# A change to a kernel

A Trainium2 kernel in Tile for eight cores. Each change is traced through the code before it is run; then its result is given, and at the end why.

## The inputs

From the reference program:

~~~python
D_MODEL = 1024
BATCH = 1
SEQ = 256
DEPTH = 2
N_MIXERS = 2
N_CONV_LAYERS = (DEPTH + 1) // 2
N_POOL_LAYERS = DEPTH // 2
CONV_WIDTH = 3
POOL_WINDOWS = (2, 4, 8, 16)
N_POOL_GROUPS = len(POOL_WINDOWS)
POOL_GROUP_W = D_MODEL // N_POOL_GROUPS
N_KEYS = 128
N_EXPERTS = N_KEYS * N_KEYS
PEER_HEADS = 8
PEER_TOPK = 16
D_QUERY = 256
D_HALF = D_QUERY // 2
TOK_CHUNK = 128
N_MOD = 6
EPS = 1e-6
kernel_name = "hybrid_shortconv_pool_peer_adaln"
_drawn_inputs = setup_float32
def setup_float32(seed: int = 0) -> dict:
    key = jax.random.key(0)
    ks = jax.random.split(key, 20)
    D = D_MODEL
    nrm = lambda k, shape, s: jax.random.normal(k, shape, jnp.float32) * s
    inv = D ** -0.5
    return {
        "x": nrm(ks[0], (BATCH, SEQ, D), 1.0),
        "c": nrm(ks[1], (BATCH, D), 1.0),
        "norm1_g": 1.0 + nrm(ks[2], (DEPTH, D), 0.05),
        "norm2_g": 1.0 + nrm(ks[3], (DEPTH, D), 0.05),
        "w_mod": nrm(ks[4], (DEPTH, D, N_MOD * D), 0.5 * inv),
        "b_mod": nrm(ks[5], (DEPTH, N_MOD * D), 0.02),
        "conv_w_in": nrm(ks[6], (N_CONV_LAYERS, D, 3 * D), inv),
        "conv_w": nrm(ks[7], (N_CONV_LAYERS, CONV_WIDTH, D), CONV_WIDTH ** -0.5),
        "conv_w_out": nrm(ks[8], (N_CONV_LAYERS, D, D), inv),
        "pool_w_in": nrm(ks[9], (N_POOL_LAYERS, D, D), inv),
        "pool_w_grp": nrm(ks[10], (N_POOL_LAYERS, N_POOL_GROUPS, POOL_GROUP_W, POOL_GROUP_W), POOL_GROUP_W ** -0.5),
        "pool_scale": 1.0 + nrm(ks[11], (N_POOL_LAYERS, D), 0.1),
        "pool_w_out": nrm(ks[12], (N_POOL_LAYERS, D, D), inv),
        "peer_w_q": nrm(ks[13], (DEPTH, D, PEER_HEADS * D_QUERY), inv),
        "peer_k1": nrm(ks[14], (DEPTH, N_KEYS, D_HALF), D_HALF ** -0.5),
        "peer_k2": nrm(ks[15], (DEPTH, N_KEYS, D_HALF), D_HALF ** -0.5),
        "peer_u": nrm(ks[16], (DEPTH, N_EXPERTS, D), inv),
        "peer_v": nrm(ks[17], (DEPTH, N_EXPERTS, D), 0.5),
        "final_g": 1.0 + nrm(ks[18], (D,), 0.05),
    }
def setup_float32(seed=0):
    import zlib
    import numpy as np
    out = dict(_drawn_inputs(seed))
    spreads = {}
    factors = {}
    for name, (base, spread) in spreads.items():
        noise = np.random.default_rng([zlib.crc32(name.encode()), seed]).standard_normal(out[name].shape)
        drawn = base * np.exp(spread * noise) if base else spread * noise
        out[name] = __import__('jax').numpy.asarray(drawn.astype(out[name].dtype))
    for name, factor in factors.items():
        out[name] = (out[name] * factor).astype(out[name].dtype)
    return out
def setup_inputs():
    return {k: jnp.asarray(v).astype(jnp.bfloat16) for k, v in setup_float32(0).items()}
~~~

## The kernel

This version passes the check below. Parts that the changes do not touch are left out, as marked.

~~~python
import contextlib
import numpy as np
import concourse.bass as bass
from concourse import mybir
BF = mybir.dt.bfloat16
F32 = mybir.dt.float32
I32 = mybir.dt.int32
ACT = mybir.ActivationFunctionType
OP = mybir.AluOpType
AX = mybir.AxisListType
ENG = mybir.EngineType
GROUPS = [list(range(8))]
# ... lines 13 to 19 stand in the diff
    return {
        "conv_w": (None, None, ALL),
        "conv_w_out": (None, None, ALL),
        "pool_w_in": (None, None, ALL),
        "pool_w_out": (None, None, ALL),
        "peer_w_q": (None, None, ALL),
        "peer_u": (None, ALL, None),
        "peer_v": (None, ALL, None),
    }
def kernel(tc, ins, outs):
    nc = tc.nc
    out = outs[0]
    pid = nc.sync.partition_id()
    cnt = np.zeros((8, 128, 260), np.float32)
    for r in range(8):
        g = r // 2
        cnt[r, :, 0:256] = 1.0 / np.minimum(np.arange(256) + 1, WINDOWS[g])
        for s in range(4):
            cnt[r, :, 256 + s] = 1.0 if s <= g else 0.0
    cnt_dram = nc.inline_tensor(cnt, name="pool_cnt")
    with contextlib.ExitStack() as es:
        W = es.enter_context(tc.sbuf_pool(name="w", bufs=1))
        PU = es.enter_context(tc.psum_pool(name="pu", bufs=2))
        PT = es.enter_context(tc.psum_pool(name="pt", bufs=2))
        PV = es.enter_context(tc.psum_pool(name="pv", bufs=2))
        PS = es.enter_context(tc.psum_pool(name="ps", bufs=2))
        es.enter_context(tc.manual_schedule())
        def T(shape, dt, name, tag=None, bufs=1):
            return W.tile(shape, dt, name=name, tag=tag or name, bufs=bufs)
        loads = []
        def dep(a, b):
            tc.add_manual_dep(a.ins, b.ins.name, mybir.DependencyInfo(mybir.DependencyClass.Sync, mybir.DependencyReason.DATA), reason="throttle")
        def load(dst, src, after=None):
            i = nc.sync.dma_start(out=dst, in_=src)
            if len(loads) >= IN_FLIGHT:
                dep(i, loads[-IN_FLIGHT])
            if after is not None:
                dep(i, after)
            loads.append(i)
            return i
        warm = T([128, 1], F32, "warm")
        nc.vector.memset(warm[:], 0.0)
        nc.scalar.activation(warm[:], warm[:], ACT.Gelu)
        rowa = T([104, 128], BF, "rowa")
        nc.scalar.dma_start(out=rowa[96:104, :], in_=ins["c"][:, :].rearrange("o (k p) -> (o k) p", p=128))
        nc.scalar.dma_start(out=rowa[0:96, :], in_=ins["b_mod"][:, :].rearrange("l (k p) -> (l k) p", p=128))
        xin = T([128, 2, 1024], BF, "xin", tag="grecv0")
        x_src = ins["x"][0, :, :].rearrange("(i p) d -> p i d", p=128)
        wm_src = [ins["w_mod"][l, :, :].rearrange("(k p) n -> p k n", p=128) for l in range(2)]
        wma = T([128, 8, 256], BF, "wma", tag="wp")
        load(xin[:, 0, :], x_src[:, 0, :])
        load(xin[:, 1, :], x_src[:, 1, :])
# ... lines 72 to 88 stand in the diff
        nc.gpsimd.iota(idx_n[:], pattern=[[0, 2], [1, 128]], base=0, channel_multiplier=0)
        idx_c = T([128, NCAND], I32, "idx_c")
        off = 0
        for lo, hi, n in BLOCKS:
            m = (hi - lo) * n
            nc.gpsimd.iota(idx_c[:, off:off + m].rearrange("p (a b) -> p a b", b=n), pattern=[[16, hi - lo], [1, n]], base=16 * lo, channel_multiplier=0)
# ... lines 95 to 100 stand in the diff
                inc = cc.remote_dma_broadcast_einops(every[:], mine[:], remote_sem=recv, repeat=pattern)
                cc.wait_inc(recv, inc, acquire=[every[:]])
        def alltoall(dst, src, pattern="R p S f -> S p R f"):
            with tc.collective(replica_groups=GROUPS, shared_outs=[dst[:]], sems=1) as cc:
# ... lines 105 to 122 stand in the diff
        nc.vector.tensor_copy(ca[:], pca[:])
        th = T([128, 8], F32, "th")
        nc.scalar.activation(th[:], ca[:, 96:104], ACT.Tanh, scale=0.5)
        nc.vector.tensor_scalar(th[:], th[:], 0.5, 0.5, op0=OP.mult, op1=OP.add)
        cact = T([128, 8], BF, "cact")
        nc.vector.tensor_tensor(cact[:], th[:], ca[:, 96:104], OP.mult)
        def gemv(wm, n, name):
            ps = PS.tile([128, n], F32, name="pmod", tag="s")
            for j in range(n):
# ... lines 132 to 162 stand in the diff
            src = ins["peer_w_q"][l, :, :].rearrange("(k p) n -> p k n", p=128)
            for k in range(0, 8, 4):
                load(wq[:, k:k + 4, :], src[:, k:k + 4, :])
            load(kin[:, 0, :], ins["peer_k1"][l, :, :])
            load(kin[:, 1, :], ins["peer_k2"][l, :, :])
            return wq, kin
        uT = [T([128, 16, 8, 128], BF, f"uT{l}") for l in range(2)]
# ... lines 170 to 176 stand in the diff
                vv[l] = T([128, 16, 1024], BF, f"vv{l}", tag="vv")
            load(vv[l][:, n, :], ins["peer_v"][l, n * 128:(n + 1) * 128, :])
        def flip(l, n, eng="act"):
            pt = PT.tile([128, 8, 128], BF, name="pt", tag="pt")
            for k in range(8):
                nc.tensor.transpose(pt[:, k, :], un[l][n][:, k * 128:(k + 1) * 128], ident[:])
            if eng == "act":
                nc.scalar.copy(uT[l][:, n], pt[:])
            else:
                nc.vector.tensor_copy(uT[l][:, n], pt[:])
        q0 = load_q(0)
        for n in range(6):
            load_u(0, n)
        for n in range(6, 16):
            load_u(0, n)
            load_v(0, n - 6)
        for n in range(10, 16):
            load_v(0, n)
        def scale_col(dst, m, g0):
            nc.vector.tensor_scalar(dst, m, 1.0, None, op0=OP.add)
            nc.vector.tensor_tensor(dst, dst, cb[:, g0:g0 + 8], OP.mult)
        pcb = PS.tile([128, 51], BF, name="pcb", tag="s")
        nc.tensor.transpose(pcb[:], rowb[:], ident[0:51, 0:51])
        cb = T([128, 51], F32, "cb")
        nc.vector.tensor_copy(cb[:], pcb[:])
        ma = T([128, 16], F32, "ma")
        nc.vector.tensor_tensor(ma[:], mod0a[:].rearrange("p r j -> p (r j)"), ca[:, 0:16], OP.add)
        A0 = T([128, 8], F32, "A0")
        scale_col(A0[:], ma[:, 8:16], 0)
        h0 = T([128, 8, 256], BF, "h0", tag="grecv1")
        for q in range(2):
            pt = PT.tile([128, 4, 256], BF, name="pt", tag="pt")
            for k in range(4):
                for i in range(2):
                    nc.tensor.transpose(pt[:, k, i * 128:(i + 1) * 128], xn[:, i, (4 * q + k) * 128:(4 * q + k + 1) * 128], ident[:])
            for k in range(4):
                kk = 4 * q + k
                if k % 2 == 0:
                    nc.vector.tensor_scalar(h0[:, kk, :], pt[:, k, :], A0[:, kk:kk + 1], ma[:, kk:kk + 1], op0=OP.mult, op1=OP.add)
                else:
# ... lines 217 to 223 stand in the diff
        nc.scalar.copy(cg[:], pcu[:, 0, :])
        v = T([128, 272], F32, "v", tag="f1")
        nc.vector.memset(v[:, 0:2], 0.0)
        nc.vector.tensor_tensor(v[:, 2:258], cg[:], pcu[:, 1, :], OP.mult)
        cv = T([128, 272], F32, "cv", tag="f2")
        nc.vector.tensor_scalar(cv[:, 0:256], v[:, 0:256], cb[:, 48:49], None, op0=OP.mult)
        nc.vector.scalar_tensor_tensor(cv[:, 0:256], v[:, 1:257], cb[:, 49:50], cv[:, 0:256], op0=OP.mult, op1=OP.add)
        nc.vector.scalar_tensor_tensor(cv[:, 0:256], v[:, 2:258], cb[:, 50:51], cv[:, 0:256], op0=OP.mult, op1=OP.add)
        gs = T([128, 256], BF, "gs")
        nc.vector.tensor_tensor(gs[:], cv[:, 0:256], pb[:], OP.mult)
        ga = T([128, 8, 256], BF, "ga", tag="gsend1")
        gather(ga, gs)
        px = PS.tile([128, 8, 32], BF, name="px", tag="s")
        for k in range(8):
# ... lines 238 to 244 stand in the diff
            n = x.shape[-1]
            tmp = T([128, 8, n], F32, "addg", tag=f"addg{n}")
            nc.vector.tensor_tensor(tmp[:], y, bc(gate, n), OP.mult)
            nc.vector.tensor_tensor(x, x, tmp[:], OP.add)
        def columns_out(w, a, gate, l, fill=None):
            py = PU.tile([128, 256], F32, name="py", tag="u")
            for k in range(8):
                nc.tensor.matmul(py[:], w[:, k, :], a[:, k, :], start=k == 0, stop=k == 7)
            ys = T([128, 8, 32], BF, f"ys{l}", tag="ys")
            nc.vector.tensor_copy(ys[:], py[:].rearrange("p (r t) -> p r t", r=8))
            yr = T([128, 8, 32], BF, f"yr{l}", tag="yr")
            alltoall(yr, ys)
            if fill:
# ... lines 258 to 263 stand in the diff
            nc.scalar.activation(sq[:], xr[:], ACT.Square)
            ps = PS.tile([128, 32], F32, name="pn", tag="s")
# ... lines 266 to 272 stand in the diff
            else:
                nc.vector.tensor_tensor(xa[:], xa[:], rb, OP.mult)
                nc.vector.tensor_tensor(dst, xa[:], bc(b, 32), OP.add)
        mb = T([128, 32], F32, "mb")
        nc.vector.tensor_tensor(mb[:], mod0b[:].rearrange("p r j -> p (r j)"), ca[:, 16:48], OP.add)
        A02 = T([128, 8], F32, "A02")
        scale_col(A02[:], mb[:, 16:24], 16)
        def fold_keys(l, wq, kin):
            pk = PS.tile([128, 2, 128], BF, name="pk", tag="s")
            for s in range(2):
                nc.tensor.transpose(pk[:, s, :], kin[:, s, :], ident[:])
            kT = T([128, 2, 128], BF, f"kT{l}", tag="kT")
            nc.scalar.copy(kT[:], pk[:])
            wp = T([128, 8, 2, 128], BF, f"wp{l}", tag="wp")
            wqT = []
            for s in range(2):
                wqT.append(T([128, 8, 128], BF, f"wqT{l}{s}", tag=("po0", "grecv1")[s]))
                pq = PT.tile([128, 8, 128], BF, name="pq", tag="pt")
                for k in range(8):
                    nc.tensor.transpose(pq[:, k, :], wq[:, k, s * 128:(s + 1) * 128], ident[:])
                nc.scalar.copy(wqT[s][:], pq[:])
                yield wp
            for s in range(2):
                for h in range(2):
                    pw = PT.tile([128, 4, 128], F32, name="pw", tag="pt")
                    for k in range(4):
                        nc.tensor.matmul(pw[:, k, :], wqT[s][:, 4 * h + k, :], kT[:, s, :], start=True, stop=True)
                    nc.scalar.copy(wp[:, 4 * h:4 * h + 4, s, :], pw[:])
                yield wp
        class Half:
            def __init__(self, l, i):
                self.l, self.i = l, i
            def R(self, shape, dt, name):
                return T(shape, dt, f"{name}{self.l}{self.i}", tag=f"{name}{self.i}")
            def scores(self, hT, wp):
                self.ps = PS.tile([128, 2, 128], F32, name="sc", tag="s")
                for k in range(8):
                    nc.tensor.matmul(self.ps[:], hT[:].rearrange("p r (j i) k -> p i (r j) k", i=2)[:, self.i, :, k], wp[:, k], start=k == 0, stop=k == 7)
            def top_keys(self):
                R = self.R
                sp = R([128, 2, 128], I32, "sp")
                nc.vector.scalar_tensor_tensor(sp[:], self.ps[:].bitcast(I32), -128, idx_n[:], op0=OP.bitwise_and, op1=OP.bitwise_or)
                spf = sp[:].bitcast(F32)
                v16 = self.v16 = R([128, 2, 16], F32, "v16")
                tmp = R([128, 2, 128], F32, "tmp")
                for s in range(2):
                    nc.vector.max(v16[:, s, 0:8], spf[:, s, :])
                for s in range(2):
                    nc.vector.match_replace(tmp[:, s, :], v16[:, s, 0:8], spf[:, s, :], -3.0e38)
                for s in range(2):
                    nc.vector.max(v16[:, s, 8:16], tmp[:, s, :])
            def top_pairs(self):
                R, v16 = self.R, self.v16
                cand = R([128, NCAND], F32, "cand")
                off = 0
                for lo, hi, n in BLOCKS:
                    m = (hi - lo) * n
                    nc.vector.tensor_tensor(cand[:, off:off + m].rearrange("p (a b) -> p a b", b=n),
                                            v16[:, 0, lo:hi].unsqueeze(2).to_broadcast([128, hi - lo, n]),
                                            v16[:, 1, 0:n].unsqueeze(1).to_broadcast([128, hi - lo, n]), OP.add)
                    off += m
                cp = R([128, NCAND], I32, "cp")
                nc.vector.scalar_tensor_tensor(cp[:], cand[:].bitcast(I32), -256, idx_c[:], op0=OP.bitwise_and, op1=OP.bitwise_or)
                cpf = cp[:].bitcast(F32)
                s16 = self.s16 = R([128, 16], F32, "s16")
                ctmp = R([128, NCAND], F32, "ctmp")
                nc.vector.max(s16[:, 0:8], cpf)
                nc.vector.match_replace(ctmp[:], s16[:, 0:8], cpf, -3.0e38)
                ii = R([128, 2, 16], I32, "ii")
                nc.vector.tensor_scalar(ii[:], v16[:].bitcast(I32), 127, None, op0=OP.bitwise_and)
                nc.vector.max(s16[:, 8:16], ctmp[:])
                self.idx = R([128, 2, 16], BF, "idx")
                nc.vector.tensor_copy(self.idx[:], ii[:])
                dd = R([128, 16], F32, "dd")
                nc.vector.tensor_scalar(dd[:], s16[:], s16[:, 0:1], 0.5, op0=OP.subtract, op1=OP.mult)
                self.tt = R([128, 16], F32, "tt")
                nc.scalar.activation(self.tt[:], dd[:], ACT.Tanh)
            def choices(self):
                R, s16, tt = self.R, self.s16, self.tt
                ab = R([128, 2, 16], I32, "ab")
                nc.vector.tensor_scalar(ab[:, 0, :], s16[:].bitcast(I32), 255, 4, op0=OP.bitwise_and, op1=OP.logical_shift_right)
                nc.vector.tensor_scalar(ab[:, 1, :], s16[:].bitcast(I32), 15, None, op0=OP.bitwise_and)
# ... lines 355 to 358 left out
                nc.vector.tensor_scalar(den[:], tt[:], -1.0, 1.0, op0=OP.mult, op1=OP.add)
                for s in range(2):
                    nc.vector.tensor_tensor(oh[:, s], oh[:, s], self.idx[:, s, :].unsqueeze(1).to_broadcast([128, 16, 16]), OP.mult)
                nc.vector.reciprocal(den[:], den[:])
                pk = R([128, 16, 3], BF, "pk")
                with nc.allow_low_precision("indices up to 127 are exact in bf16"):
                    nc.vector.tensor_reduce(pk[:].rearrange("p k q -> p q k")[:, 0:2, :], oh[:], AX.X, OP.add)
                ex = R([128, 16], F32, "ex")
                zz = R([128, 1], F32, "zz")
                nc.vector.scalar_tensor_tensor(ex[:], tt[:], 1.0, den[:], op0=OP.add, op1=OP.mult, accum_out=zz[:])
                nc.vector.reciprocal(zz[:], zz[:])
                nc.vector.tensor_scalar(pk[:, :, 2], ex[:], zz[:, 0:1], None, op0=OP.mult)
# ... lines 371 to 375 left out
            def listed(self):
                pl = PS.tile([128, 3, 16], F32, name="pl", tag="s")
                for q in range(3):
                    nc.tensor.matmul(pl[:, q, :], self.tk[:, :, :, q].rearrange("j h k -> j (h k)"), ident[0:16, 0:16], start=True, stop=True)
                self.sel = T([128, 3, 16], BF, "sel", tag=f"sel{self.i}")
                nc.vector.tensor_copy(self.sel[:], pl[:])
                self.gsend = T([128, 8, 16, 16], BF, "gsend", tag=f"gsend{self.i}")
            def one_hots(self, c):
                def cols8(q):
                    return self.sel[:, q, 8 * c:8 * c + 8].unsqueeze(1).to_broadcast([128, 128, 8])
                oa = T([128, 128, 8], BF, "oa", bufs=2)
                ob = T([128, 128, 8], BF, "ob", bufs=2)
                nc.vector.tensor_tensor(oa[:], iota_r[:], cols8(0), OP.is_equal)
                nc.vector.tensor_tensor(ob[:], iota_r[:], cols8(1), OP.is_equal)
                nc.vector.tensor_tensor(oa[:], oa[:], cols8(2), OP.mult)
                self.oab = oa, ob
            def gates(self, c):
                oa, ob = self.oab
                for q in range(2):
                    pg = PT.tile([128, 4, 128], F32, name="pg", tag="pt")
                    for j in range(4):
                        nc.tensor.matmul(pg[:, j, :], ob[:, :, 4 * q + j], oa[:, :, 4 * q + j], start=True, stop=True)
                    jj = 8 * c + 4 * q
                    nc.scalar.copy(self.gsend[:, :, :, jj:jj + 4], pg[:].rearrange("p j (s e) -> p s e j", s=8))
                if c == 1:
                    self.grecv = T([128, 8, 16, 16], BF, f"grecv{self.l}{self.i}", tag=f"grecv{self.i}")
                    alltoall(self.grecv, self.gsend, "R p S e j -> S p R e j")
            def gated(self, act, q):
                if q == 0:
                    self.a = T([128, 16, 8, 16], BF, f"am{self.l}{self.i}", tag=f"gsend{self.i}")
                    self.po = T([128, 8, 8, 16], BF, f"po{self.l}{self.i}", tag=f"po{self.i}")
                av = act[:].rearrange("p e i (r j) -> p e i r j", r=8)[:, :, self.i]
                gv = self.grecv[:].rearrange("p r e j -> p e r j")
                e = 4 * q
                nc.vector.tensor_tensor(self.a[:, e:e + 4], av[:, e:e + 4], gv[:, e:e + 4], OP.mult)
            def values(self, d):
                l, i = self.l, self.i
                if d % 4 == 0:
                    self.pv = PV.tile([128, 4, 8, 16], F32, name="pv", tag="pv")
                for e in range(16):
                    nc.tensor.matmul(self.pv[:, d % 4], vv[l][:, e, d * 128:(d + 1) * 128], self.a[:, e], start=e == 0, stop=e == 15)
                if d % 4 == 3:
                    nc.scalar.copy(self.po[:, :, d - 3:d + 1, :], self.pv[:].rearrange("p d r j -> p r d j"))
                if d == 7:
                    self.rv = T([128, 8, 8, 16], BF, f"rv{l}{i}", tag=f"rv{i}")
                    alltoall(self.rv, self.po, "R p S k t -> S p R k t")
            def collect(self, gate):
                pr = PS.tile([128, 8, 16], F32, name="pr", tag="s")
                for r in range(8):
                    nc.tensor.matmul(pr[:], ident[:], self.rv[:, r], start=r == 0, stop=r == 7)
                add_gated(pr[:], gate, xr[:].rearrange("p k (j i) -> p i k j", i=2)[:, self.i])
        def peer(l, wp, a2, b2, g2, flips, places, in_values, tail, before):
            hm = T([128, 32, 8], BF, f"hm{l}", tag="hm")
# ... lines 429 to 434 stand in the diff
            for i in range(2):
                h[i].scores(hT, wp)
            act = T([128, 16, 2, 128], BF, f"act{l}", tag="act")
            hv = hT[:].rearrange("p r (j i) k -> p i (r j) k", i=2)
            steps = [
                h[0].top_keys, h[0].top_pairs, h[0].choices, h[1].top_keys,
                h[0].listed, lambda: h[0].one_hots(0), lambda: h[0].gates(0), lambda: h[0].one_hots(1), lambda: h[0].gates(1),
                h[1].top_pairs, h[1].choices, lambda: h[0].gated(act, 0), lambda: h[0].gated(act, 1), lambda: h[0].gated(act, 2), lambda: h[0].gated(act, 3),
                h[1].listed, lambda: h[1].one_hots(0), lambda: h[1].gates(0), lambda: h[1].one_hots(1), lambda: h[1].gates(1),
            ]
            pu = None
            n = 0
            for e in range(16):
                if e in flips:
                    for x in flips[e]:
                        flip(l, x)
                if e % 2 == 0:
                    pu = PU.tile([128, 2, 256], F32, name="pu", tag="u")
                for k in range(8):
                    nc.tensor.matmul(pu[:, e % 2, :], uT[l][:, e, k, :], hv[:, :, :, k], start=k == 0, stop=k == 7)
                if e % 2 == 1:
                    nc.scalar.activation(act[:, e - 1:e + 1].rearrange("p e i t -> p e (i t)"), pu[:], ACT.Gelu)
                while n < len(steps) and n < len(places) and places[n] <= e:
                    steps[n]()
                    n += 1
            for d in range(8):
                while n < len(steps) and places[n] <= 16 + d:
                    steps[n]()
                    n += 1
                h[0].values(d)
            for q in range(4):
                h[1].gated(act, q)
            for d in range(8):
                h[1].values(d)
                if d == 3:
                    h[0].collect(g2)
                if d in in_values:
                    in_values[d]()
            if tail:
                tail()
            h[1].collect(g2)
# ... lines 476 to 485 stand in the diff
            load(pwi[:], ins["pool_w_in"][0, :, :].rearrange("(k p) n -> p k n", p=128))
# ... lines 487 to 496 stand in the diff
            scale_col(A1[:, 0, :], m1[:, 8:16], 8)
            scale_col(A1[:, 1, :], m1[:, 32:40], 24)
        def layer1_fold():
# ... lines 500 to 506 stand in the diff
                for x in range(8):
                    gi, o = 4 * hh + x // 2, x % 2
                    nc.tensor.transpose(pg[:, x, :], grp[:, gi // 2, gi % 2, o * 128:(o + 1) * 128], ident[:])
                nc.scalar.copy(gT[:, 4 * hh:4 * hh + 4].rearrange("p a o n -> p (a o) n"), pg[:])
            for hh in range(2):
                pm = PT.tile([128, 4, 128], F32, name="pm", tag="pt")
                for x in range(4):
                    gi = 4 * hh + x
                    for o in range(2):
                        nc.tensor.matmul(pm[:, x, :], gT[:, gi, o, :], pwo[:, 2 * (gi // 2) + o, :], start=o == 0, stop=o == 1)
                nc.scalar.copy(mcol[:, 4 * hh:4 * hh + 4, :], pm[:])
# ... lines 518 to 535 stand in the diff
        h1 = T([128, 32, 8], BF, "h1", tag="hm")
# ... lines 537 to 544 stand in the diff
        wins = [T([128, 272], F32, f"win{s}", tag=f"f{s % 2}") for s in range(2)]
        up = T([128, 272], F32, "up", tag="f2")
        for t in (up, *wins):
            nc.gpsimd.memset(t[:, 0:16], 0.0)
        nc.vector.tensor_copy(up[:, 16:272], pup[:])
        src = up
        for s in range(4):
            dst = wins[s % 2]
            n = 1 << s
            nc.vector.scalar_tensor_tensor(dst[:, 16:272], src[:, 16 - n:272 - n], cnt_sb[:, 256 + s:257 + s], src[:, 16:272], op0=OP.mult, op1=OP.add)
            src = dst
        nc.vector.tensor_tensor(src[:, 16:272], src[:, 16:272], cnt_sb[:, 0:256], OP.mult)
        pooled = T([128, 256], BF, "pooled", tag="gs")
# ... lines 558 to 570 stand in the diff
        for k in range(8):
            j, b = k // 2, k % 2
            nc.tensor.transpose(pf[32 * j:32 * j + 32, b * 128:(b + 1) * 128], fin[:, k, :], ident[:])
        fo = T([128, 256], BF, "fo", tag="gs")
        nc.vector.tensor_copy(fo[:], pf[:])
        fall = T([128, 8, 256], BF, "fall", tag="hT")
        gather(fall, fo)
        for j in range(4):
            eng = nc.sync if j % 2 == 0 else nc.scalar
            eng.dma_start(out=out[0, :, j * 256:(j + 1) * 256].rearrange("(r t) f -> t r f", r=8), in_=fall[32 * j:32 * j + 32])
~~~

## The check

Each version is built for the chip and then run in the instruction-level simulator with its race detector on. The run must end, and the outputs must be finite and agree with the reference within bounds. A version can fail by a data race, a semaphore race, a deadlock, NaN or inf, wrong values, a read of memory that it has not written, or a refusal by the build. The simulator fills memory that was never written with NaN and refuses most reads of bytes that still belong to an earlier tile. Tile gives a tile its slot at its first write; tiles of one tag take their slots in the order in which the code first writes them, while other ready work may be reordered; a deadlock over slots is found when the kernel is built.

## Change 1, to the kernel above

~~~diff
--- before.py
+++ after.py
@@ -13,7 +13,7 @@
 ALL = ("core_a", "core_b", "hbm")
 EPS = 1e-6
 WINDOWS = (2, 4, 8, 16)
-IN_FLIGHT = 4
+IN_FLIGHT = 3
 BLOCKS = ((0, 2, 16), (2, 8, 5), (8, 16, 1))
 NCAND = sum((hi - lo) * n for lo, hi, n in BLOCKS)
 def input_shard_spec():
@@ -72,17 +72,14 @@
         for k in range(0, 8, 4):
             wma_in = load(wma[:, k:k + 4, :], wm_src[0][:, k:k + 4, bass.ds(pid * 256, 256)])
         rowb = T([51, 128], BF, "rowb")
-        nc.scalar.dma_start(out=rowb[0:16, :], in_=ins["norm1_g"][:, :].rearrange("l (k p) -> (l k) p", p=128))
-        nc.scalar.dma_start(out=rowb[16:32, :], in_=ins["norm2_g"][:, :].rearrange("l (k p) -> (l k) p", p=128))
-        nc.scalar.dma_start(out=rowb[32:40, :], in_=ins["final_g"][:].rearrange("(k p) -> k p", p=128))
-        nc.scalar.dma_start(out=rowb[40:48, :], in_=ins["pool_scale"][:, :].rearrange("o (k p) -> (o k) p", p=128))
-        nc.scalar.dma_start(out=rowb[48:51, :], in_=ins["conv_w"][0, :, :])
         ident = T([128, 128], BF, "ident")
         nc.gpsimd.memset(ident[:], 1.0)
         nc.gpsimd.affine_select(out=ident[:], in_=ident[:], compare_op=OP.is_equal, fill=0.0, base=0,
                                 pattern=[[-1, 128]], channel_multiplier=1)
         ones = T([128, 128], BF, "ones")
         nc.vector.memset(ones[:], 1.0)
+        spun = T([128, 384], BF, "spun")
+        nc.vector.memset(spun[:], 0.0)
         iota_r = T([128, 128, 8], BF, "iota_r")
         nc.gpsimd.iota(iota_r[:], pattern=[[1, 128], [0, 8]], base=0, channel_multiplier=0, allow_small_or_imprecise_dtypes=True)
         idx_n = T([128, 2, 128], I32, "idx_n")
@@ -95,6 +92,11 @@
             off += m
         iota16 = T([128, 16], I32, "iota16")
         nc.gpsimd.iota(iota16[:], pattern=[[1, 16]], base=0, channel_multiplier=0)
+        nc.gpsimd.dma_start(out=rowb[0:16, :], in_=ins["norm1_g"][:, :].rearrange("l (k p) -> (l k) p", p=128))
+        nc.gpsimd.dma_start(out=rowb[16:32, :], in_=ins["norm2_g"][:, :].rearrange("l (k p) -> (l k) p", p=128))
+        nc.gpsimd.dma_start(out=rowb[32:40, :], in_=ins["final_g"][:].rearrange("(k p) -> k p", p=128))
+        nc.gpsimd.dma_start(out=rowb[40:48, :], in_=ins["pool_scale"][:, :].rearrange("o (k p) -> (o k) p", p=128))
+        nc.gpsimd.dma_start(out=rowb[48:51, :], in_=ins["conv_w"][0, :, :])
         def gather(every, mine, pattern="R p f -> S p R f"):
             with tc.collective(replica_groups=GROUPS, shared_outs=[every[:]], sems=1) as cc:
                 (recv,) = cc.sems
@@ -105,18 +107,17 @@
                 (recv,) = cc.sems
                 inc = cc.remote_dma_broadcast_einops(dst[:], src[:], remote_sem=recv, rearrange=pattern)
                 cc.wait_inc(recv, inc, acquire=[dst[:]])
-        def rsqrt(dst, src, name):
-            n = src.shape[-1]
-            ms = T([128, n], F32, f"ms_{name}", tag=f"ms{n}")
-            t = T([128, n], F32, f"nt_{name}", tag=f"nt{n}")
-            nc.vector.tensor_scalar(ms[:], src, 1.0 / 1024, EPS, op0=OP.mult, op1=OP.add)
-            yi = dst.bitcast(I32)
-            nc.vector.tensor_scalar(yi, ms[:].bitcast(I32), 1, 0x7fffffff, op0=OP.logical_shift_right, op1=OP.bitwise_xor)
-            nc.vector.tensor_scalar(yi, yi, 0x5f3759df - 0x7fffffff, None, op0=OP.add)
-            for _ in range(2):
-                nc.vector.tensor_tensor(t[:], dst, dst, OP.mult)
-                nc.vector.scalar_tensor_tensor(t[:], t[:], -0.5, ms[:], op0=OP.mult, op1=OP.mult)
-                nc.vector.scalar_tensor_tensor(dst, t[:], 1.5, dst, op0=OP.add, op1=OP.mult)
+        eps = T([128, 1], F32, "eps")
+        nc.vector.memset(eps[:], EPS)
+        def table(func):
+            nc.scalar.activation(warm[:], warm[:], func)
+        def rsqrt(dst, src):
+            nc.scalar.activation(dst, src, ACT.Sqrt, scale=1.0 / 1024, bias=eps[:])
+            nc.vector.reciprocal(dst, dst)
+        scratch = PV.tile([128, 512], F32, name="scratch", tag="pv")
+        def spin(n):
+            for _ in range(n):
+                nc.tensor.matmul(scratch[:, 0:384], ones[:], spun[:], start=True, stop=True)
         pca = PS.tile([128, 104], BF, name="pca", tag="s")
         nc.tensor.transpose(pca[:], rowa[:], ident[0:104, 0:104])
         ca = T([128, 104], F32, "ca")
@@ -132,31 +133,40 @@
                 for k in range(8):
                     nc.tensor.matmul(ps[:, j:j + 1], wm[:, k, j * 128:(j + 1) * 128], cact[:, k:k + 1], start=k == 0, stop=k == 7)
             mine = T([128, n], F32, f"mm_{name}")
+            every = T([128, 8, n], F32, f"me_{name}")
+            return ps, mine, every
+        def gemv_all(wm, n, name):
+            ps, mine, every = gemv(wm, n, name)
             nc.vector.tensor_copy(mine[:], ps[:])
-            every = T([128, 8, n], F32, f"me_{name}")
             gather(every, mine)
             return every
+        spin(4)
+        mod0a = gemv(wma, 2, "0a")
+        table(ACT.Sqrt)
         ssum = T([128, 2], F32, "ssum")
         xn = T([128, 2, 1024], BF, "xn", tag="gsend0")
         junk = T([128, 2, 1024], BF, "junk", tag="hT")
         rst = T([128, 2], F32, "rst")
         nc.scalar.activation(junk[:, 0, :], xin[:, 0, :], ACT.Square, accum_out=ssum[:, 0:1])
         nc.vector.scalar_tensor_tensor(junk[:, 1, :], xin[:, 1, :], 1.0, xin[:, 1, :], op0=OP.mult, op1=OP.mult, accum_out=ssum[:, 1:2])
-        rsqrt(rst[:], ssum[:], "x")
+        mod0a_sent = nc.vector.tensor_copy(mod0a[1][:], mod0a[0][:])
+        gather(mod0a[2], mod0a[1])
+        rsqrt(rst[:], ssum[:])
         nc.scalar.activation(xn[:, 0, :], xin[:, 0, :], ACT.Copy, scale=rst[:, 0:1])
         nc.vector.tensor_scalar(xn[:, 1, :], xin[:, 1, :], rst[:, 1:2], None, op0=OP.mult)
-        mod0a = gemv(wma, 2, "0a")
+        mod0a = mod0a[2]
+        spin(6)
         cwin = T([128, 3, 8, 128], BF, "cwin", tag="act")
         cw_src = ins["conv_w_in"][0, :, :].rearrange("(k p) n -> p k n", p=128)
-        for n, q in enumerate((1, 2, 0)):
-            load(cwin[:, q, :, :], cw_src[:, :, bass.ds(pid * 128 + 1024 * q, 128)], after=wma_in if n == 1 else None)
+        for n, q in enumerate((2, 1, 0)):
+            load(cwin[:, q, :, :], cw_src[:, :, bass.ds(pid * 128 + 1024 * q, 128)], after=mod0a_sent if n == 1 else None)
         cwo = T([128, 8, 128], BF, "cwo", tag="pwo")
         load(cwo[:], ins["conv_w_out"][0, :, :].rearrange("(k p) n -> p k n", p=128))
+        wmb = T([128, 8, 512], BF, "wmb", tag="wm")
+        for k in range(0, 8, 2):
+            load(wmb[:, k:k + 2, :], wm_src[0][:, k:k + 2, bass.ds(pid * 512 + 2048, 512)])
         xown_in = T([32, 1024], BF, "xown_in", tag="po0")
         load(xown_in[:], ins["x"][0, bass.ds(pid * 32, 32), :])
-        wmb = T([128, 8, 512], BF, "wmb", tag="wm")
-        for k in range(0, 8, 4):
-            load(wmb[:, k:k + 4, :], wm_src[0][:, k:k + 4, bass.ds(pid * 512 + 2048, 512)])
         def load_q(l):
             wq = T([128, 8, 256], BF, f"wq{l}", tag="wq")
             kin = T([128, 2, 128], BF, f"kin{l}", tag="kin")
@@ -170,7 +180,7 @@
         vv = [None, None]
         un = [[], []]
         def load_u(l, n):
-            un[l].append(T([128, 1024], BF, "un", bufs=3))
+            un[l].append(T([128, 1024], BF, "un", bufs=5))
             load(un[l][n][:], ins["peer_u"][l, n * 128:(n + 1) * 128, :])
         def load_v(l, n):
             if n == 0:
@@ -217,7 +227,7 @@
                     nc.scalar.activation(h0[:, kk, :], pt[:, k, :], ACT.Identity, scale=A0[:, kk:kk + 1], bias=ma[:, kk:kk + 1])
         pb = PU.tile([128, 256], F32, name="pb", tag="u")
         pcu = PU.tile([128, 2, 256], F32, name="pcu", tag="u")
-        for q, dst in ((1, pcu[:, 0, :]), (2, pcu[:, 1, :]), (0, pb[:])):
+        for q, dst in ((2, pcu[:, 1, :]), (1, pcu[:, 0, :]), (0, pb[:])):
             for k in range(8):
                 nc.tensor.matmul(dst, cwin[:, q, k, :], h0[:, k, :], start=k == 0, stop=k == 7)
         cg = T([128, 256], F32, "cg", tag="f0")
@@ -238,7 +248,7 @@
             nc.tensor.transpose(px[:, k, :], xown_in[:, k * 128:(k + 1) * 128], ident[0:32, 0:32])
         xr = T([128, 8, 32], F32, "xr")
         nc.scalar.copy(xr[:], px[:])
-        mod0b = gemv(wmb, 4, "0b")
+        mod0b = gemv_all(wmb, 4, "0b")
         def bc(col, n):
             return col.unsqueeze(2).to_broadcast([128, 8, n])
         def add_gated(y, gate, x):
@@ -258,6 +268,7 @@
                 fill()
             add_gated(yr[:], gate, xr[:])
         def normed(dst, a, b):
+            table(ACT.Sqrt)
             xa = T([128, 8, 32], F32, "xa")
             nc.gpsimd.tensor_tensor(xa[:], xr[:], bc(a, 32), OP.mult)
             sq = T([128, 8, 32], BF, "sq")
@@ -266,7 +277,7 @@
             for k in range(8):
                 nc.tensor.matmul(ps[:], ones[:], sq[:, k, :], start=k == 0, stop=k == 7)
             r = T([128, 32], F32, "rstd")
-            rsqrt(r[:], ps[:], "n")
+            rsqrt(r[:], ps[:])
             rb = r[:].unsqueeze(1).to_broadcast([128, 8, 32])
             if b is None:
                 nc.vector.tensor_tensor(dst, xa[:], rb, OP.mult)
@@ -429,6 +440,7 @@
             normed(hm[:].rearrange("p t k -> p k t"), a2, b2)
             hT = T([128, 8, 32, 8], BF, f"hT{l}", tag="hT")
             gather(hT, hm, "R p t k -> S p R t k")
+            table(ACT.Gelu)
             for f in before:
                 f()
             h = [Half(l, i) for i in range(2)]
@@ -476,10 +488,8 @@
         later = {}
         def layer1_loads():
             wm1 = later["wm1"] = T([128, 8, 768], BF, "wm1", tag="wm")
-            for k in range(0, 8, 2):
-                load(wm1[:, k:k + 2, :], wm_src[1][:, k:k + 2, bass.ds(pid * 768, 768)])
-            grp = later["grp"] = T([128, 4, 2, 256], BF, "grp")
-            load(grp[:], ins["pool_w_grp"][0, :, :, :].rearrange("g (i p) o -> p g i o", p=128))
+            for k in range(8):
+                load(wm1[:, k:k + 1, :], wm_src[1][:, k:k + 1, bass.ds(pid * 768, 768)])
             pwo = later["pwo"] = T([128, 8, 128], BF, "pwo")
             load(pwo[:], ins["pool_w_out"][0, :, :].rearrange("(k p) n -> p k n", p=128))
             pwi = later["pwi"] = T([128, 8, 128], BF, "pwi")
@@ -487,10 +497,14 @@
             cnt_sb = later["cnt"] = T([128, 260], F32, "cnt_sb")
             load(cnt_sb[:], cnt_dram[bass.ds(pid, 1), :, :].rearrange("o p n -> (o p) n"))
             later["q1"] = load_q(1)
-            for n in range(16):
+            for n in range(5):
+                load_u(1, n)
+            grp = later["grp"] = T([128, 4, 2, 256], BF, "grp", tag="gsend0")
+            load(grp[:], ins["pool_w_grp"][0, :, :, :].rearrange("g (i p) o -> p g i o", p=128))
+            for n in range(5, 16):
                 load_u(1, n)
         def layer1_mods():
-            every = gemv(later["wm1"], 6, "1")
+            every = gemv_all(later["wm1"], 6, "1")
             m1 = later["m1"] = T([128, 48], F32, "m1")
             nc.vector.tensor_tensor(m1[:], every[:].rearrange("p r j -> p (r j)"), ca[:, 48:96], OP.add)
             A1 = later["A1"] = T([128, 2, 8], F32, "A1")
@@ -500,7 +514,7 @@
             pwo, grp = later["pwo"], later["grp"]
             for k in range(8):
                 nc.scalar.activation(pwo[:, k, :], pwo[:, k, :], ACT.Copy, scale=cb[:, 40 + k:41 + k])
-            mcol = later["mcol"] = T([128, 8, 128], BF, "mcol")
+            mcol = later["mcol"] = T([128, 8, 128], BF, "mcol", tag="rv0")
             gT = T([128, 8, 2, 128], BF, "gT", tag="grecv0")
             for hh in range(2):
                 pg = PT.tile([128, 8, 128], BF, name="pgt", tag="pt")
@@ -518,18 +532,22 @@
         def layer1_keys():
             for wp in fold_keys(1, *later["q1"]):
                 later["wp1"] = wp
+        fold = fold_keys(0, *q0)
+        next(fold)
+        later["wp0"] = next(fold)
+        flip(0, 0, "dve")
+        next(fold)
+        next(fold)
         def conv_fill():
-            for x in fold_keys(0, *q0):
-                later["wp0"] = x
-            flip(0, 0)
             flip(0, 1)
+            flip(0, 2)
         columns_out(cwo, ga, mb[:, 0:8], 0, fill=conv_fill)
         layer1_loads()
         peer(0, later["wp0"], A02[:], mb[:, 8:16], mb[:, 24:32],
-             flips={e: [e + 4] for e in range(0, 12)},
-             places=[0, 0, 1, 2, 6, 6, 8, 8, 10, 10, 11, 13, 13, 13, 15, 16, 16, 17, 18, 19],
-             in_values={1: layer1_mods, 5: layer1_fold}, tail=layer1_keys,
-             before=[lambda: flip(0, 2), lambda: flip(0, 3)])
+             flips={e: [e + 7] for e in range(0, 9)},
+             places=[0, 0, 1, 2, 4, 4, 6, 6, 7, 7, 8, 13, 13, 13, 13, 13, 13, 15, 15, 17],
+             in_values={1: layer1_mods}, tail=layer1_fold,
+             before=[lambda: flip(0, 3), lambda: flip(0, 4), lambda: flip(0, 5), lambda: flip(0, 6)])
         for n in range(16):
             load_v(1, n)
         m1, A1, cnt_sb = later["m1"], later["A1"], later["cnt"]
@@ -537,8 +555,7 @@
         normed(h1[:].rearrange("p t k -> p k t"), A1[:, 0, :], m1[:, 0:8])
         hA = T([128, 8, 32, 8], BF, "hA", tag="hT")
         gather(hA, h1, "R p t k -> S p R t k")
-        for n in range(0, 4):
-            flip(1, n)
+        layer1_keys()
         pup = PU.tile([128, 256], F32, name="pup", tag="u")
         for k in range(8):
             nc.tensor.matmul(pup[:], later["pwi"][:, k, :], hA[:, :, :, k], start=k == 0, stop=k == 7)
@@ -558,13 +575,13 @@
         nc.vector.tensor_tensor(pooled[:], src[:, 16:272], up[:, 16:272], OP.subtract)
         pa = T([128, 8, 256], BF, "pa", tag="gsend1")
         gather(pa, pooled)
-        for n in range(4, 8):
+        for n in range(0, 6):
             flip(1, n)
-        columns_out(later["mcol"], pa, m1[:, 16:24], 1, fill=lambda: [flip(1, n) for n in (8, 9)])
+        columns_out(later["mcol"], pa, m1[:, 16:24], 1, fill=lambda: [flip(1, n) for n in (6, 7)])
         peer(1, later["wp1"], A1[:, 1, :], m1[:, 24:32], m1[:, 40:48],
-             flips={e: [e + 12] for e in range(0, 4)},
+             flips={e: [e + 11] for e in range(0, 5)},
              places=[0, 0, 1, 4, 6, 6, 9, 9, 11, 11, 13, 15, 15, 15, 15, 17, 17, 19, 19, 21],
-             in_values={}, tail=None, before=[lambda: flip(1, 10), lambda: flip(1, 11)])
+             in_values={}, tail=None, before=[lambda: flip(1, 8), lambda: flip(1, 9), lambda: flip(1, 10)])
         fin = T([128, 8, 32], BF, "fin")
         normed(fin[:], cb[:, 32:40], None)
         pf = PS.tile([128, 256], BF, name="pf", tag="s")
~~~

### Trace

1. The hunks in order.
 - `IN_FLIGHT` 4 to 3: the load throttle.
 - The `rowb` loads move to the gpsimd queue; a new `spun` tile is set by memset.
 - `rsqrt` becomes ACT Sqrt plus reciprocal. `eps`, `table` and a `scratch` tile (PSUM tag `pv`) are new.
 - `gemv` returns three tiles; `gemv_all` does the gather. `mod0a` is sent earlier. `cwin` order becomes 2, 1, 0 with a new `after`. `wmb` loads come in four pieces, ahead of `xown_in`.
 - `un` bufs 3 to 5.
 - The conv matmul order changes; `table` calls enter `normed` and `peer`.
 - `wm1` loads come in eight pieces. `grp` moves after five `load_u(1, n)` and takes tag `gsend0`. `mcol` takes tag `rv0`.
 - `fold_keys(0)` runs before `columns_out`; the flips and places change; `layer1_fold` becomes the tail; `layer1_keys` moves after the `hA` gather.

2. Throttle. `dep(i, loads[-IN_FLIGHT])` reads the third-last load instead of the fourth, and each edge points backwards. For `cwin`, `after=mod0a_sent` names a DVE copy of the `pmod` tile, whose inputs are `wma` and `cact`. Those come from earlier loads and from `rowa` on the scalar queue. No edge returns to `cwin`, so this closes.

3. New operands. `eps` is [128, 1] fp32, memset before any `rsqrt`, and is the bias of an activation, whose bias the Trainium skill's ScalarE page allows as a per-partition pointer. `ps` in `normed` is fp32 PSUM read by ACT into SBUF. `warm` holds 0 from its memset and goes through Gelu and Sqrt in place, which stays finite. `spun` and `ones` are both memset above `spin`. The `spin` output of 384 fp32 columns is 1536 bytes, inside one bank. `scratch` is never read; the later `pv` tiles overwrite with `start=e == 0`. Nothing fails here.

4. Does the `gemv` split leave a name unbound? `mod0a = gemv(...)` is a tuple. The copy writes `mod0a[1]`, the gather fills `mod0a[2]`, then `mod0a = mod0a[2]`, which the `ma` line reads. `mod0b` and layer 1 use `gemv_all`, which returns `every`. The names are bound.

5. Early key fold. The generator yields twice in its first loop and twice in its second, so four `next` calls do all the work. `later["wp0"] = next(fold)` receives the same `wp` every time. `wqT00` takes `po0` after `xown_in`, whose readers are the earlier `px` transposes. `wqT01` takes `grecv1` after `h0`, read by the earlier conv matmuls. `wp` follows `wma`. No later write is needed to free any of these slots.

6. Flips of layer 0. `flip(0, 0)` is early, 1 and 2 are in `conv_fill`, 3 to 6 in `before`, and `e + 7` for e = 0..8 gives 7 to 15. All 16 occur once. With five `un` slots, `load_u(0, 5)` waits for flip 0 and `load_u(1, n)` waits for flip `11 + n` of layer 0: n = 0 needs flip 11 (e = 4), n = 3 needs flip 14 (e = 7), n = 4 needs flip 15 (e = 8). In layer 1, 0 to 5, 6 to 7, 8 to 10 and 11 to 15 are again complete.

7. Tag `gsend0`, bufs 1. Its writers in code order are now: `xn`; then `grp`, by the `load(grp[:], ...)` inside `layer1_loads()`; then `self.gsend` of `h[0]`, first written by the copy in `gates`; then `self.a` of `h[0]`. The call `layer1_loads()` stands before `peer(0, ...)`, so `grp` comes before `gsend`. Who reads `grp` last? The transposes `grp[:, gi // 2, gi % 2, ...]` in `layer1_fold`, now `tail=layer1_fold`, called after every `h[1].values(d)`. The question is whether `gsend` can get the slot before the tail.

8. Steps by place. `steps[6]` is `h[0].gates(0)` and `places[6]` is 6, so it is issued at e = 6. It runs `nc.scalar.copy(self.gsend[...], pg[:]...)`. That first write of `gsend` needs `grp` released, and so needs the tail's transposes done.
 - The tail follows `h[0].values`, whose matmuls read `self.a[:, e]`.
 - `self.a` is written from `grecv`, which is filled by the alltoall from `gsend`.
 - The cycle is: `gsend` write, `grp` release, tail, values, `a`, `gsend`.

9. Could reordering let the tail's transposes run early? They write `pgt`, a `PT` tile of tag `pt` with two slots, and tiles of one tag are first written in code order. `gates(0)` makes two `pg` tiles, both released only by the blocked copies into `gsend`. The next `pt` tile, flip 14 at e = 7, finds both slots held, and `pgt` stands far behind it. So the PE cannot reach `pgt`.

10. Could `grp` at least be loaded? Its load comes after `load_u(1, 4)` on the sync queue, and that needs flip 15 at e = 8, behind the stuck flip 14. Step 8 therefore has a second, shorter loop: `gsend` waits for `grp`, `grp`'s load is queued behind a `un` slot, and that slot waits for a flip whose PSUM slot is held by the `pg` that waits for `gsend`. Neither loop depends on timing.

11. Remaining tags. `mcol` on `rv0` is first written in the tail, after `h[0].collect` at d = 3 has read `rv0`; its last readers in layer 1's `columns_out` come before the next `rv0` tile. `gT` on `grecv0` comes after `gated` of `h[0]`. `layer1_keys` uses `po0` and `grecv1` after layer 0's last use of them. These do not cycle.

12. Space. `un` adds 4096 bytes per partition and `spun` 768; giving `grp` and `mcol` shared tags removes 4096 and 2048, and the old `rsqrt` temporaries go too. The growth is not positive, so no space refusal is expected.

13. Weighing. The only fault found is the slot order on `gsend0`. It holds on every schedule that keeps a tag's first writes in code order, and a slot deadlock is met at the build, ahead of any value or race. The lines left out (the `gather` body details, parts of `choices`) do not bear on it. The forecast is a deadlock through `grp` holding the slot that `h[0].gsend` needs.

Verdict before the run: it deadlocks (chance of passing: 4 in 100).

### Result

The version deadlocked.

~~~text
concourse.bass_interp.DeadlockException: Deadlock detected!
Tile pt_875 (needed by I-876, InstMatmult from kernel.py::192) is waiting for a slot of tag 'pt' (without tag= or offset=, a tile's tag is its name) of pool 'pt' (bufs=2); all of that tag's slots are held by pg_858, pg_864.
Tile un_538 (needed by I-539, InstDMACopy from kernel.py::53) is waiting for a slot of tag 'un' (without tag= or offset=, a tile's tag is its name) of pool 'w' (bufs=5); all of that tag's slots are held by un_264, un_267, un_532, un_534, un_536.
If the tiles on a line above must be live at the same time, raise bufs= for their tag or give some of them another tag.
Core 0, ins I-541, InstDMACopy from kernel.py::53 deadlocked waiting for instruction I-539, InstDMACopy from kernel.py::53 to start in instruction I-541
Core 0, ins I-543, InstDMACopy from kernel.py::53 deadlocked waiting for instruction I-541, InstDMACopy from kernel.py::53 to start in instruction I-543
Core 0, ins I-551, InstDMACopy from kernel.py::53 deadlocked waiting for instruction I-545, InstDMACopy from kernels/tile_own_03b22d2140e
~~~

## Trying a fix

Steps 7 to 10 found it: `pg_858` and `pg_864` hold `pt` against `pt_875`, which keeps `un_538` waiting. `grp` must take `gsend0` after `self.a`. Separately, `places[14] = 13` issues `gated(act, 3)`, which reads `act[:, 12:16]`, before the e = 15 activation writes entries 14 and 15.

~~~diff
--- before.py
+++ after.py
@@ -500,9 +500,9 @@
             for n in range(5):
                 load_u(1, n)
+        def layer1_mods():
             grp = later["grp"] = T([128, 4, 2, 256], BF, "grp", tag="gsend0")
             load(grp[:], ins["pool_w_grp"][0, :, :, :].rearrange("g (i p) o -> p g i o", p=128))
             for n in range(5, 16):
                 load_u(1, n)
-        def layer1_mods():
             every = gemv_all(later["wm1"], 6, "1")
             m1 = later["m1"] = T([128, 48], F32, "m1")
@@ -546,5 +546,5 @@
         peer(0, later["wp0"], A02[:], mb[:, 8:16], mb[:, 24:32],
              flips={e: [e + 7] for e in range(0, 9)},
-             places=[0, 0, 1, 2, 4, 4, 6, 6, 7, 7, 8, 13, 13, 13, 13, 13, 13, 15, 15, 17],
+             places=[0, 0, 1, 2, 4, 4, 6, 6, 7, 7, 8, 13, 13, 13, 15, 15, 15, 15, 15, 17],
              in_values={1: layer1_mods}, tail=layer1_fold,
              before=[lambda: flip(0, 3), lambda: flip(0, 4), lambda: flip(0, 5), lambda: flip(0, 6)])
~~~

`layer1_mods` runs at d = 1 of `h[1].values`, after every read of `h[0].a`, so `grp` can load before the tail. `load_u(1, 0)` to `load_u(1, 4)` need only layer 0's flips 11 to 15; the moved loads need layer 1's flips 0 to 10. No tile grows, so space is unchanged. With place 15, `gated(act, 3)` follows all its writes. A further hidden fault in the reordered start remains the main risk. Chance of passing: 82 in 100.

The patched version passed the check.

The run confirms that the patched version builds and passes the check; it was not run on a chip. The patch cures the fault and keeps the shared tag. It gives up the early `grp` load and moves `h[1]`'s `listed` and `one_hots(0)` from e = 13 to 15. No run tested either hunk alone, but the `places` hunk leaves `places[6]` at 6 and so cannot remove the deadlock. "must take `gsend0` after `self.a`" holds only while `grp` keeps that tag: another tag could serve if its space and its order of first writes allow it. Of "the moved loads", `grp`'s waits for `h[0]`'s values, not layer 1's flips.

## Why change 1 failed

Rule, from the check's description above: a tile gets its slot at its first write, and tiles of one tag are first written in code order. In the kernel before the change `grp` had its own tag, so `gsend` never waited for it. The printed part of the message, which is cut off, names `pt` and `un` but not `gsend0`: that the two `pg` tiles wait on `gsend0` follows from the code, and the patched run agrees.

A second rule concerns `places`: a step must be issued after the writes it reads. The kernel before the change had `places[14] = 15`, which kept `gated(act, 3)` behind the last activation of `act`. The deadlock came first, so no run shows the result of breaking this rule.

On a chip. The build stops while the instructions are being ordered, so no program exists and nothing reaches a chip.

The trace in hindsight. Steps 7 and 8 decided it: the "gsend0" order and `places[6]` being 6. One aside is false: step 13 counts `gather` body details among the lines left out, but that body is printed between the kernel and the diff; only lines 355 to 358 and 371 to 375 are missing. Step 13 also calls the slot order the only fault found: the trace had not compared `places[14]` with the activation at e = 15, which the code shows as a second fault. The verdict rests on neither.

Recounted: load_u(1, 3) does wait for flip 14, `un` grows by 2 × 2048 = 4096 bytes, and four `next` calls do all the work of the fold. The load queue already stops at n = 3, one load before the load_u(1, 4) that step 10 cites. The two loops in steps 8 and 10 both start from the early place of `grp` on "gsend0", and the patched version has neither.

To carry over. When a tile is moved onto a one-slot shared tag, list that tag's first writes in code order and check that neither a tile's writes nor its readers need a later tile of the tag. Here both did: the transposes of `grp` stood behind `gsend`, and its load was queued behind a `un` slot that `gsend` had to free. When steps are moved earlier, check each one against the writes it reads.
